# A change to a kernel

A Trainium2 kernel in raw Bass. Each change is traced through the code before it is run; then its result is given, and at the end why.

## The inputs

From the reference program:

~~~python
D_MODEL = 1024
BATCH = 1
SEQ = 256
DEPTH = 1
HEAD_DIM = 64
N_FOX_HEADS = 8
N_DSA_HEADS = 8
N_IDX_HEADS = 4
IDX_DIM = 64
TOPK_MAX = 256
Q_BLOCK = 128
N_BUCKETS = 32
MAX_DISTANCE = 128
D_FF = 4 * D_MODEL
EPS = 1e-6
FOX_W = N_FOX_HEADS * HEAD_DIM
DSA_W = N_DSA_HEADS * HEAD_DIM
SPLIT_SIZES = [
    FOX_W, FOX_W, FOX_W,
    N_FOX_HEADS,
    DSA_W, DSA_W, DSA_W,
    N_IDX_HEADS * IDX_DIM,
    IDX_DIM,
    N_IDX_HEADS,
    D_MODEL, D_MODEL,
]
D_IN = int(sum(SPLIT_SIZES))
SPLIT_POINTS = [int(v) for v in np.cumsum(SPLIT_SIZES)[:-1]]
DEPTH_2 = 2
CHUNK = 64
MEM_LEN = 256
N_A_LAYERS = DEPTH_2 // 2
N_B_LAYERS = DEPTH_2 - N_A_LAYERS
MEM_HEADS = 4
MEM_HEAD_DIM = 64
MEM_W = MEM_HEADS * MEM_HEAD_DIM
MAIN_W = D_MODEL - MEM_W
CONV_W = MAIN_W
CONV_K = 3
DIFF_HEAD_DIM = 64
DIFF_HEADS = MAIN_W // (2 * DIFF_HEAD_DIM)
DIFF_QK = DIFF_HEADS * DIFF_HEAD_DIM
ROPE_DIM = DIFF_HEAD_DIM // 4
ROPE_THETA = 500000.0
D_FF_2 = 4 * D_MODEL
SUBLN_EPS = 1e-5
def setup_inputs(seed=0):
    out = dict(first_inputs(seed))
    for name, value in second_inputs(seed + 1).items():
        if name != "x":
            out[name + "_2"] = value
    return out
def setup_inputs(seed=0):
    import zlib
    import numpy as np
    out = dict(_drawn_inputs(seed))
    spreads = {}
    factors = {'g_norm1': 3.106,
     'b_forget': 4.674,
     'g_norm2': 2.995,
     'norm_mlp_2': 4.221,
     'b_q_norm_2': 8.0,
     'b_lam_2': 3.909,
     'b_subln_2': 8.0,
     'kv_norm_2': 6.675,
     'k_norm_2': 8.0,
     'mem_norm_2': 8.0,
     'mem_q_norm_2': 8.0,
     'mem_k_norm_2': 8.0}
    for name, (base, spread) in spreads.items():
        noise = np.random.default_rng([zlib.crc32(name.encode()), seed]).standard_normal(out[name].shape)
        drawn = base * np.exp(spread * noise) if base else spread * noise
        out[name] = __import__('jax').numpy.asarray(drawn.astype(out[name].dtype))
    for name, factor in factors.items():
        out[name] = (out[name] * factor).astype(out[name].dtype)
    return out
~~~

## The kernel

This version passes the check below. Parts that the changes do not touch are left out, as marked.

~~~python
from contextlib import ExitStack
import numpy as np
import concourse.bass as bass
from concourse import mybir
F32 = mybir.dt.float32
F32R = mybir.dt.float32r
ALU = mybir.AluOpType
ACT = mybir.ActivationFunctionType
AX = mybir.AxisListType
P = 128
T = 256
TT = T // P
D = 1024
KT = D // P
HD = 64
HEADS = 8
IDX_HEADS = 4
TOPK = T // 4
FF = 4 * D
MEM_HEADS = 4
MEM_W = MEM_HEADS * HD
MAIN_W = D - MEM_W
CT = MAIN_W // P
DIFF_HEADS = MAIN_W // (2 * HD)
EPS = 1e-6
SUBLN_EPS = 1e-5
LAM_INIT = 0.8 - 0.6 * float(np.exp(-0.3 * 1))
MASKED = -1e30
PICKED = -3e38
C_QF, C_KF, C_VF, C_F = 0, 512, 1024, 1536
C_QD, C_KD, C_VD = 1544, 2056, 2568
C_QI, C_KI, C_WI = 3080, 3336, 3400
C_GF, C_GD = 3404, 4428
V_C, V_ADA, V_G1, V_G2, V_GF, V_MIX, V_MLP, V_KV, V_MEM = 0, 8, 56, 64, 72, 80, 96, 112, 120
V_CONV, V_SUBLN, V_BQ, V_K, V_MQ, V_MK = 128, 146, 147, 148, 149, 151
V_COLUMNS = 153
RING = 4
PARTS_RING = 3
AHEAD = 2
FF_STEPS = FF // 512
ADA_UNITS = 24
ADA_FIRST = 8
ADA_PE, ADA_DVE, ADA_POOL = (0, 4, 6), (1, 3, 5, 7), (2, *range(ADA_FIRST, ADA_UNITS))
ADA_LATE = {**{6 + 2 * i: ADA_FIRST + i for i in range(12)}, **{36 + 4 * i: 20 + i for i in range(4)}}
LOAD_LAG, COLUMNS_LAG = 2, 3
EARLY_COLUMNS = len(ADA_DVE) + 1
def plan_loads():
    early = ["w0", "a0", "a1", "a2", "w1", "a3", "w2", "a4", "a5", "w3", "a6", "a7", "w4"]
    order = [(what[0], int(what[1:])) for what in early]
    for n in range(5, N_UNITS):
        order.append(("w", n))
        if n - LOAD_LAG in ADA_LATE:
            order.append(("a", ADA_LATE[n - LOAD_LAG]))
    return order
def plan_units(w):
    units = []
    def n_unit(name, src, col, user, pieces=None):
        cols = src.rearrange("(k p) n -> p k n", p=P)
        pieces = pieces or [(0, col, 256)]
        units.append(("N", name, [(at, cols[:, :, c:c + width]) for at, c, width in pieces], user))
    def k_unit(name, src, row, col, user=None):
        rows = src[row:row + 512, col:col + 512].rearrange("(k p) n -> p k n", p=P)
        units.append(("K", name, [(0, rows)], user))
    def mlp(name, up, down):
        for j in range(FF_STEPS + 1):
            if j < FF_STEPS:
                n_unit(f"{name}.up", up, 512 * j, "a")
                n_unit(f"{name}.up", up, 512 * j + 256, "a")
            if j >= 1:
                k_unit(f"{name}.down", down, 512 * (j - 1), 0)
                k_unit(f"{name}.down", down, 512 * (j - 1), 512)
    for l in range(2):
        n_unit(f"mem{l}.k", w["w_mem_kv"][l], 0, "a")
        n_unit(f"mem{l}.v", w["w_mem_kv"][l], MEM_W, "a")
    w_in = w["w_in"]
    n_unit("idx.k", w_in, 0, "a", [(0, C_KI, 64), (64, C_KI, 128), (192, C_F, 64)])
    n_unit("idx.q", w_in, C_QI, "a")
    for c in (C_QF, C_KF, C_VF):
        n_unit("fox", w_in, c, "a")
        n_unit("fox", w_in, c + 256, "a")
    for i in range(4):
        n_unit("gate.fox", w_in, C_GF + 256 * i, "a")
    for c in (C_QD, C_KD, C_VD):
        n_unit("dsa", w_in, c, "a")
        n_unit("dsa", w_in, c + 256, "a")
    for i in range(4):
        n_unit("gate.dsa", w_in, C_GD + 256 * i, "a")
    for name in ("w_branch_fox", "w_branch_dsa"):
        k_unit("branch", w[name], 0, 0)
        k_unit("branch", w[name], 0, 512)
    for i in range(4):
        n_unit("out", w["w_out"], 256 * i, "v")
    mlp("mlp0", w["w_mlp1"], w["w_mlp2"])
    a_in = w["a_w_in"][0]
# ... lines 95 to 110 left out
    return units
N_MEM, N_IDX, N_FOX, N_GF, N_DSA, N_GD, N_BR, N_OUT, N_MLP0 = 0, 4, 6, 12, 16, 22, 26, 30, 34
N_QM0, N_CONV, N_O0, N_MLP1, N_K, N_Q, N_V, N_O1, N_MLP2 = 66, 67, 76, 80, 112, 115, 119, 122, 126
N_UNITS = 158
MISC = (["sum0", "sum1", "qk.mem0", "row", "qk.mem1", "wi"] + [f"fox{g}" for g in range(4)]
# ... lines 116 to 119 left out
POWERS = [m for m in MISC if m[:3] in ("sum", "qk.")]
POWERS.insert(POWERS.index("sum3") + 1, "sum4")
QK_NORMS = [m for m in MISC if m.startswith("qk.")]
ROPES = [m for m in MISC if m.startswith("rope.")]
SPREAD = POWERS
# ... lines 125 to 129 left out
    def __init__(self):
        self.n = 0
    def up(self, k=1):
        self.n += k
        return self.n
# ... lines 135 to 148 left out
    for base in (0, HD):
# ... lines 150 to 164 left out
def two_blocks(nc, x, mem, w, vectors, tables, out):
    units = plan_units(w)
    assert len(units) == N_UNITS
    loads = plan_loads()
    slot_of = {n: n % RING for n in range(N_UNITS)}
    value_of, slot_count = {}, [0] * RING
    for n in range(N_UNITS):
        slot_count[n % RING] += 16 * len(units[n][2])
        value_of[n] = slot_count[n % RING]
    lin_bank, before, evac_value = [], [], []
    emptied, order = {"a": 0, "v": 0}, []
# ... lines 176 to 193 left out
    with ctx:
        def sb(name, shape, dt=F32):
            return ctx.enter_context(nc.sbuf_tensor(name, shape, dt))
        def sem(name):
            return ctx.enter_context(nc.semaphore(name))
        w_raw = sb("w_raw", [P, RING, 2048])
        w_hi = sb("w_hi", [P, PARTS_RING, 2048], F32R)
        w_lo = sb("w_lo", [P, PARTS_RING, 2048], F32R)
        ada_raw = sb("ada_raw", [P, 2, 2048])
        xT = sb("xT", [P, KT, T])
# ... lines 204 to 217 left out
        mem_v = sb("mem_v", [P, 2, TT, MEM_W])
# ... lines 219 to 228 left out
        def flat(t, a, b):
            return t[:, a:b, :].rearrange("p a n -> p (a n)")
# ... lines 231 to 247 left out
        S_WI, S_MAX, S_NMAX, S_SUM, S_INV, S_DOT, S_LAM, S_NLAM = 8, 16, 20, 24, 32, 36, 38, 40
        S_DMAX, S_DNMAX, S_DSUM, S_DINV, S_OSS, S_ORSTD = 44, 52, 60, 68, 76, 80
        bank = [ctx.enter_context(nc.psum_tensor(f"bank{i}", [P, 512], F32)) for i in range(8)]
        lin, acc, ps_ada, ps_misc = bank[0:2], bank[2:6], bank[6], bank[7]
        bias_dram = nc.dram_tensor("bias_rows", (HEADS, 384), F32, kind="Internal").ap()
        raw_full = [sem(f"raw_full{s}") for s in range(RING)]
        ada_full = [sem(f"ada_full{s}") for s in range(4)]
        consts_in, vec_in, x_in, small_in = (sem(s) for s in ("consts_in", "vec_in", "x_in", "small_in"))
# ... lines 256 to 278 left out
        CAUSAL_BLOCKS, CAUSAL_SPAN = [(0, 0, 0), (1, 0, 128), (1, 1, 256)], [(0, 128), (128, 384)]
        FULL_BLOCKS, FULL_SPAN = [(0, 0, 0), (0, 1, 128), (1, 0, 256), (1, 1, 384)], [(0, 256), (256, 512)]
        def ada_tiles(a):
            raw = ada_early[a % 4] if a < ADA_FIRST else ada_raw[:, a % 2, :]
            return raw.rearrange("p (k n) -> p k n", k=KT)
        def ada_slot(a):
            return a % 4 if a < ADA_FIRST else 2 * (a % 2)
        def ada_loaded(a):
            if a < ADA_FIRST:
                return 16 * (a // 4 + 1)
            return 16 * (2 + (a - ADA_FIRST) // 2 + 1)
        def pool_turn(a):
            return ADA_POOL.index(a)
        def up_unit(n0, step):
            return n0 + (4 * step - 2 if step else 0)
        def down_unit(n0, step):
            return n0 + min(4 + 4 * step, 30)
        block = ctx.enter_context(nc.Block())
        @block.sync
        def _(sp):
            def slot_view(n, at, width):
                slot = w_raw[:, slot_of[n], :]
                if units[n][0] == "N":
                    return slot.rearrange("p (k n) -> p k n", k=KT)[:, :, at:at + width]
                return slot.rearrange("p (k n) -> p k n", k=4)
            position = {what: i for i, what in enumerate(loads)}
            def load_unit(n):
                if n >= RING:
                    sp.wait_ge(lo_w, n - RING + 1)
                for at, src in units[n][2]:
                    sp.dma_start(slot_view(n, at, src.shape[-1]), src).then_inc(raw_full[slot_of[n]], 16)
            def load_ada(a):
                if a in (4, 8, 9):
                    sp.wait_ge(ada_used, {4: 1, 8: 2, 9: 3}[a])
                elif a in (5, 7):
                    sp.wait_ge(ada_vector, (a - 3) // 2)
                elif a == 6:
                    sp.wait_ge(ada_part_sum, 1)
                elif a > 9:
                    sp.wait_ge(ada_part_sum, pool_turn(a - 2) + 1)
                cols = w["w_ada"].rearrange("(k p) n -> p k n", p=P)[:, :, 256 * a:256 * a + 256]
                sp.dma_start(ada_tiles(a), cols).then_inc(ada_full[ada_slot(a)], 16)
            def load(first, last):
                for kind, n in loads[position[first]:position[last] + 1]:
                    (load_unit if kind == "w" else load_ada)(n)
# ... lines 324 to 351 left out
        def _(pe):
            pairs = Count()
            def mm(dst, lhsT, rhs, start, stop):
                return pe.matmul(dst, lhsT, rhs, start=start, stop=stop, skip_group_check=True)
            def into_misc(name):
                if misc_no[name]:
                    pe.wait_ge(misc_read, misc_no[name])
            def start_unit(n):
                pe.wait_ge(lo_w, n + 1)
                if before[n]:
                    user, value = before[n]
                    pe.wait_ge(evac_a if user == "a" else evac_v, value)
            def product(n, hi, lo, first_tile=0, banks=None, start=True, bank_order=False, job=None):
                start_unit(n)
                banks = banks or [lin[lin_bank[n]]]
                kts, nts = (KT, 2) if units[n][0] == "N" else (4, 4)
                wh = w_hi[:, n % PARTS_RING, :].rearrange("p (k n) -> p k n", k=kts)
                wl = w_lo[:, n % PARTS_RING, :].rearrange("p (k n) -> p k n", k=kts)
                order = [(kt, nt) for kt in range(kts) for nt in range(nts)]
                if bank_order:
# ... lines 372 to 388 left out
            def part(n, pair, hi, lo, first=False, last=False, products="hl"):
                wh, wl = (t[:, n % PARTS_RING, :].rearrange("p (k n) -> p k n", k=KT) for t in (w_hi, w_lo))
                which = [(w, x) for w, x, kind in ((wh, hi, "h"), (wl, hi, "h"), (wh, lo, "l")) if kind in products]
                for kt in (2 * pair, 2 * pair + 1):
                    for nt in range(2):
                        for i, (w, x) in enumerate(which):
                            ins = mm(lin[lin_bank[n]][:, nt * T:nt * T + T], w[:, kt, nt * P:nt * P + P], x[:, kt, :],
                                     first and kt % 2 == 0 and nt == 0 and i == 0,
                                     last and kt % 2 == 1 and i == len(which) - 1)
                if last:
                    ins.then_inc(unit_done, 1)
# ... lines 400 to 420 left out
            def in_order(job):
                return [(pair, job + pair) for pair in range(4)]
            def product_tok(n, hi, lo):
                start_unit(n)
                wh = w_hi[:, n % PARTS_RING, :].rearrange("p (k n) -> p k n", k=KT)
                wl = w_lo[:, n % PARTS_RING, :].rearrange("p (k n) -> p k n", k=KT)
                for kt in range(KT):
                    for tt in range(TT):
                        for i, (a, b) in enumerate(((hi, wh), (lo, wh), (hi, wl))):
                            last = mm(lin[lin_bank[n]][:, tt * T:tt * T + T], a[:, kt, tt * P:tt * P + P], b[:, kt, :],
                                      kt == 0 and tt == 0 and i == 0, kt == KT - 1 and i == 2)
                last.then_inc(unit_done, 1)
            def ada_direct(a):
                tiles = ada_tiles(a)
                pe.wait_ge(ada_full[ada_slot(a)], ada_loaded(a))
                pe.wait_ge(vec_in, 16)
                for nt in range(2):
                    for kt in range(KT):
                        last = mm(ps_ada[:, 2 * a + nt:2 * a + nt + 1], tiles[:, kt, nt * P:nt * P + P],
                                  vec[:, V_C + kt:V_C + kt + 1], kt == 0, kt == KT - 1)
                last.then_inc(ada_used, 1)
            def ada_columns(a, part, over):
                for nt in range(2):
                    last = mm(ps_ada[:, 2 * a + nt:2 * a + nt + 1], part[:, nt * P:nt * P + P], over, True, True)
                last.then_inc(ada_done, 1)
            def ada_unit(a):
                pe.wait_ge(ada_part_sum, pool_turn(a) + 1)
                if a == ADA_FIRST:
                    pe.wait_ge(ada_ready, 1)
                ada_columns(a, ada_late[:, pool_turn(a) % 2, :], ones[:, 0:1])
            def ada_behind(n):
                if n - COLUMNS_LAG in ADA_LATE:
                    ada_unit(ADA_LATE[n - COLUMNS_LAG])
            def add_squares(s, q):
                if q == 0:
                    into_misc(f"sum{s}")
                pe.wait_ge(sq_ready, 4 * s + q + 1)
                for i in range(2):
                    for tt in range(TT):
                        last = mm(ps_misc[:, tt:tt + 1], probs[:, q % 2, i * T + tt * P:i * T + tt * P + P], ones[:, 0:1],
                                  q == 0 and i == 0 and tt == 0, q == 3 and i == 1)
                last.then_inc(misc_full if q == 3 else sq_used, 1)
            def spread_sum(s, bank):
                name = f"sum{s}"
                pe.wait_ge(root_ready, power_no[name] + 1)
                if bank is ps_ada:
                    pe.wait_ge(spread_read, spread_no[name])
                for tt in range(TT):
                    at = root_at[name] + tt
                    last = mm(bank[:, tt * P:tt * P + P], root[:, at:at + 1].to_broadcast([P, P]), ident, True, True)
                last.then_inc(spread_full, 1)
            def qk_squares(name, n):
                into_misc("qk." + name)
                pe.wait_ge(evac_a, evac_value[n])
                for tt in range(TT):
                    for a in range(2):
                        c0, at = a * T + tt * P, 4 * tt + 2 * a
                        last = mm(ps_misc[:, at:at + 2], probs[:, qk_no["qk." + name] % 2, c0:c0 + P], head_ones, True, True)
                last.then_inc(misc_full, 1)
            def spread_qk(name, bank):
                name = "qk." + name
                pe.wait_ge(root_ready, power_no[name] + 1)
                if bank is ps_ada:
                    pe.wait_ge(spread_read, spread_no[name])
                for a in range(2):
                    for tt in range(TT):
                        for h in range(2):
                            at = root_at[name] + 4 * tt + 2 * a + h
                            last = mm(bank[HD * h:HD * h + HD, a * T + tt * P:a * T + tt * P + P],
                                      root[:, at:at + 1].to_broadcast([P, HD]), ident, True, True)
                last.then_inc(spread_full, 1)
            def rotate(name, src):
                into_misc("rope." + name)
                pe.wait_ge(qk_normed, qk_no["qk." + name] + 1)
                mm(ps_misc[:, :], perm, src, True, True).then_inc(misc_full, 1)
            def to_T(dst_banks, src, sem_done, wait_q=None):
                for q, dst in enumerate(dst_banks):
                    if wait_q:
                        wait_q(q)
                    for i in range(2):
                        for tt in range(TT):
                            c0 = (2 * q + i) * P
                            last = pe.transpose(dst[:, i * T + tt * P:i * T + tt * P + P], src[:, tt, c0:c0 + P], ident)
                    last.then_inc(sem_done, 1)
            def scores(q_tile, k_tile, span):
                for odd in range(2):
                    base = HD * odd
                    for tt, (c0, c1) in enumerate(span):
                        last = mm(acc[odd][:, c0:c1], q_tile[base:base + HD, tt * P:tt * P + P],
                                  k_tile[base:base + HD, 0:c1 - c0], True, True)
                    last.then_inc(score_mm, 1)
            def attention(name, n_pairs, q_tile, k_tile, values, blocks, span, filler):
                scores(q_tile(0), k_tile(0), span)
                for g in range(n_pairs):
                    filler(g)
                    G = pairs.up() - 1
# ... lines 517 to 536 left out
            def finish_stream(n, hi, lo, s):
                product(n + 2, hi, lo)
                add_squares(s, 0)
                add_squares(s, 1)
                product(n + 3, hi, lo)
                add_squares(s, 2)
                add_squares(s, 3)
# ... lines 544 to 555 left out
            pe.wait_ge(small_in, 48)
            mm(ps_misc[0:HEADS, 0:384], rel[0:33, :], buckets[0:33, :], True, True).then_inc(misc_full, 1)
            ada_direct(4)
            product(2, u_hi, u_lo)
# ... lines 560 to 566 left out
            for n in range(N_IDX, N_GF):
# ... lines 568 to 581 left out
                if n == 6:
                    pe.wait_ge(evac_a, evac_value[5])
                    pe.wait_ge(spread_read, 4)
                    for h in range(IDX_HEADS):
                        base = HD * (h % 2)
                        for tt, (c0, c1) in enumerate(CAUSAL_SPAN):
                            last = mm(acc[h][:, c0:c1], qi[base:base + HD, h // 2, tt * P:tt * P + P],
                                      ki[base:base + HD, 0:c1 - c0], True, True)
                        last.then_inc(idx_mm, 1)
                if n == 8:
# ... lines 592 to 594 left out
                    for h in range(HEADS):
                        last = mm(acc[h // 2][:, (h % 2) * T:(h % 2) * T + T], head_bias[:, h, 0:P], f_cum, True, True)
                        if h % 2:
                            last.then_inc(f_bc, 1)
            def with_ada(n, multiply):
                multiply(n, h_hi, h_lo)
                ada_behind(n)
            pe.wait_ge(f_copied, 4)
            pe.wait_ge(evac_a, evac_value[11])
            attention("fox", 4, lambda g: qk[:, g, :], lambda g: qk[:, 4 + g, :],
                      lambda h, s: v_tok[:, s, h * HD:h * HD + HD], CAUSAL_BLOCKS, CAUSAL_SPAN,
                      lambda g: with_ada(N_GF + g, product))
            with_ada(N_DSA, product)
            pe.wait_ge(misc_read, misc_no["fox3"] + 1)
            to_T(acc[0:2], y_tok, y_turned)
            for n in range(N_DSA + 1, N_GD):
                with_ada(n, product if n < N_DSA + 4 else product_tok)
            pe.wait_ge(fresh_ready, J_DSA)
            pe.wait_ge(evac_a, evac_value[N_GD - 1])
# ... lines 614 to 623 left out
            pe.wait_ge(branch_done, 4)
            product(N_BR + 3, u_hi, u_lo, 4, acc[2:4], bank_order=True)
            ada_behind(N_BR + 3)
            ada_behind(N_BR + 5)
# ... lines 628 to 630 left out
                def up(step):
                    for n in (up_unit(n0, step), up_unit(n0, step) + 1):
                        product(n, h_hi, h_lo)
                        ada_behind(n)
                def down(step):
                    pe.wait_ge(fresh_lo, job_u + 2 * step + 2)
                    for half in range(2):
                        n = down_unit(n0, step) + half
                        product(n, u_hi, u_lo, 4 * (step % 2), acc[2 * half:2 * half + 2], start=step == 0,
                                bank_order=step == FF_STEPS - 1)
                        ada_behind(n)
# ... lines 642 to 651 left out
            for j in range(2):
                for tt in range(TT):
                    last = mm(ps_misc[:, 2 * j + tt:2 * j + tt + 1], sq_sum[:, j, tt * P:tt * P + P], ones[:, 0:1], True, True)
            last.then_inc(misc_full, 1)
            pe.wait_ge(root_ready, power_no["sum4"] + 1)
            pe.wait_ge(spread_read, spread_no["sum3"])
            for j, name in enumerate(("sum3", "sum4")):
                for tt in range(TT):
                    at = root_at[name] + tt
                    last = mm(ps_ada[:, j * T + tt * P:j * T + tt * P + P], root[:, at:at + 1].to_broadcast([P, P]), ident,
                              True, True)
            last.then_inc(spread_full, 2)
            product_two(N_QM0, h_hi, h_lo, in_order(J_H4))
# ... lines 665 to 708 left out
            def values_unit(g):
                product_tok(N_V + 1 + g, h_hi, h_lo)
                if g == 0:
                    spread_qk("q2", ps_ada)
                    rotate("q1", flat(big, 12, 14))
                else:
                    rotate("q2", flat(big, 14, 16))
# ... lines 716 to 719 left out
            def d_scores(h):
                base, odd = HD * (h % 2), h % 2
                for m in range(2):
                    for tt, (c0, c1) in enumerate(CAUSAL_SPAN):
                        last = mm(acc[2 * odd + m][:, c0:c1], diff_q[base:base + HD, 3 * m + h // 2, tt * P:tt * P + P],
                                  qk[base:base + HD, 3 * m + h // 2, 0:c1 - c0], True, True)
                last.then_inc(d_score, 1)
            def turn_o(h):
                into_misc(f"oT{h}")
                pe.wait_ge(o_scaled, h + 1)
                for tt in range(TT):
                    last = pe.transpose(ps_misc[:, tt * P:tt * P + P], y_tok[:, tt, (h % 2) * P:(h % 2) * P + P], ident)
                last.then_inc(misc_full, 1)
# ... lines 733 to 737 left out
            for h in range(DIFF_HEADS):
# ... lines 739 to 758 left out
                if h in (1, 2):
                    start_unit(N_O1 + h - 1)
                    pe.wait_ge(fresh_lo, J_YM1 + 1)
                    part(N_O1 + h - 1, 3, u_hi, u_lo, first=True)
                if h in (4, 5):
                    pe.wait_ge(fresh_lo, J_DIFF + 1)
# ... lines 765 to 773 left out
            for m in range(2):
                part(N_O1 + m, 2, u_hi, u_lo, last=True, products="l")
            finish_stream(N_O1, u_hi, u_lo, 7)
            mlp(N_MLP2, 7, J_H7, J_MLP2)
        @block.scalar
        def _(act):
            def link(ins):
                ins.then_inc(chain_a, 1)
                act.wait_ge(chain_a, 1)
            def scale_ada(a):
                tiles = ada_tiles(a)
                act.wait_ge(ada_full[ada_slot(a)], ada_loaded(a))
                for k in range(KT):
                    last = act.activation(tiles[:, k, :], tiles[:, k, :], ACT.Copy, scale=vec[:, V_C + k:V_C + k + 1])
                last.then_inc(ada_scaled, 1)
            def split_w(n, late=False):
                if n >= N_UNITS:
                    return
                act.wait_ge(raw_full[slot_of[n]], value_of[n])
                if n >= PARTS_RING:
                    act.wait_ge(unit_done, n - PARTS_RING + 1)
                act.activation(w_hi[:, n % PARTS_RING, :], w_raw[:, slot_of[n], :], ACT.Copy).then_inc(hi_w, 1)
                if n in ADA_LATE and not late:
                    scale_ada(ADA_LATE[n])
            def split_h(job, hi, tile, free=None):
                act.wait_ge(fresh_ready, job + 1)
                if free:
                    act.wait_ge(unit_done, free)
                act.activation(flat(hi, tile, tile + 2), fresh[:, job % 2, :], ACT.Copy).then_inc(fresh_hi, 1)
            def evac(n, dst, func=ACT.Copy, scale=1.0):
                act.wait_ge(unit_done, n + 1)
                act.activation(dst, lin[lin_bank[n]][:, :], func, scale=scale).then_inc(evac_a, 1)
            def evac_qk(name, n, dst):
                act.wait_ge(unit_done, n + 1)
                act.activation(dst, lin[lin_bank[n]][:, :], ACT.Copy)
                i = qk_no["qk." + name]
                if i >= 2:
                    act.wait_ge(misc_full, misc_no[QK_NORMS[i - 2]] + 1)
                act.activation(probs[:, i % 2, :], lin[lin_bank[n]][:, :], ACT.Square).then_inc(evac_a, 1)
            def square_pair(s, q, src):
                if q >= 2:
                    act.wait_ge(sq_used, 3 * s + q - 1)
                elif s:
                    act.wait_ge(misc_full, misc_no[f"sum{s - 1}"] + 1)
                act.activation(probs[:, q % 2, :], src, ACT.Square).then_inc(sq_ready, 1)
            def square_x(s):
                for q in range(4):
                    act.wait_ge(xt_ready, 4 * (s - 2) + q + 1)
                    square_pair(s, q, flat(xT, 2 * q, 2 * q + 2))
            def exps(G, span, from_bank=False):
                for odd in range(2):
                    h = 2 * G + odd
                    act.wait_ge(score_max, h + 1)
                    if from_bank and h >= 2:
                        act.wait_ge(turned, h - 1)
                    for tt, (c0, c1) in enumerate(span):
                        at = 2 * odd + tt
                        last = act.activation(probs[:, odd, c0:c1], (acc[odd] if from_bank else probs[:, odd, :])[:, c0:c1],
                                              ACT.Exp, bias=stat[:, S_NMAX + at:S_NMAX + at + 1],
                                              accum_out=stat[:, S_SUM + 4 * (G % 2) + at:S_SUM + 4 * (G % 2) + at + 1])
                    last.then_inc(exp_done, 1)
            def copy_turned(name, g, G, width):
                before_me = misc_no[f"{name}{g}"]
                for odd in range(2):
                    h = 2 * G + odd
                    act.wait_ge(turned, h + 1)
                    if g >= 1:
                        act.wait_ge(misc_full, before_me)
                    act.activation(probsT[:, odd, 0:width], acc[2 + odd][:, 0:width], ACT.Copy).then_inc(turned_copied, 1)
            def sigmoid_unit(n, tile):
                evac(n, flat(big, tile, tile + 2), ACT.Tanh, 0.5)
            for q in range(4):
                act.wait_ge(mem_in[q // 2], 16)
                square_pair(0, q, flat(memT, 2 * q, 2 * q + 2))
            act.wait_ge(x_in, 16)
            for q in range(4):
                square_pair(1, q, flat(xT, 2 * q, 2 * q + 2))
            split_w(0)
            for q in range(4):
                split_h(J_MEM + q, u_hi, 2 * q)
            split_w(1)
            act.wait_ge(misc_full, misc_no["sum1"] + 1)
            evac_qk("mem0", 0, flat(mem_k[:, 0], 0, 2))
            scale_ada(2)
            split_w(2)
            evac(1, flat(mem_v[:, 0], 0, 2))
            split_w(3)
            evac_qk("mem1", 2, flat(mem_k[:, 1], 0, 2))
            split_w(4)
            for q in range(4):
                split_h(J_H1 + q, h_hi, 2 * q)
            split_w(5)
            evac(3, flat(mem_v[:, 1], 0, 2))
            split_w(6)
            act.wait_ge(unit_done, 5)
            act.activation(ki, lin[lin_bank[4]][:, 0:T], ACT.Copy)
            act.activation(f_raw, lin[lin_bank[4]][:, T:2 * T], ACT.Copy).then_inc(evac_a, 1)
            split_w(7)
            evac(5, v_tok[:, 0, :], scale=HD ** -0.5)
            act.wait_ge(f_in, 1)
            link(act.activation(f_low[64:64 + HEADS, :], f_low[64:64 + HEADS, :], ACT.Exp))
            act.activation(f_low[64:64 + HEADS, :], f_low[64:64 + HEADS, :], ACT.Ln, bias=1.0).then_inc(f_ln, 1)
            split_w(8)
            evac(6, flat(qk, 0, 2), scale=HD ** -0.5)
            act.wait_ge(misc_full, misc_no["qk.mem1"] + 1)
            for h in range(IDX_HEADS):
                act.wait_ge(idx_mm, h + 1)
                if h >= 2:
                    act.wait_ge(idx_added, h - 1)
                act.activation(probs[:, h % 2, 0:384], acc[h][:, 0:384], ACT.Relu).then_inc(idx_relu, 1)
            split_w(9)
            evac(7, flat(qk, 2, 4), scale=HD ** -0.5)
            split_w(10)
            evac(8, flat(qk, 4, 6))
            for q in range(4):
                act.wait_ge(f_bc, 4)
                act.activation(head_bias[:, 2 * q:2 * q + 2, 128:384], acc[q][:, :].rearrange("p (h s) -> p h s", h=2),
                               ACT.Copy, scale=-1.0).then_inc(f_copied, 1)
            split_w(11)
            evac(9, flat(qk, 6, 8))
            for n in (10, 11):
                split_w(n + AHEAD)
                act.wait_ge(unit_done, n + 1)
                c0 = 256 * (n - 10)
                act.activation(v_tok[:, :, c0:c0 + 256], lin[lin_bank[n]][:, :].rearrange("p (t c) -> p t c", t=TT),
                               ACT.Copy).then_inc(evac_a, 1)
            act.wait_ge(bias_out, 16)
            for g in range(4):
                exps(G_FOX + g, CAUSAL_SPAN)
                split_w(N_GF + g + AHEAD, late=True)
                copy_turned("fox", g, G_FOX + g, 384)
                sigmoid_unit(N_GF + g, 2 * g)
                if N_GF + g + AHEAD in ADA_LATE:
                    scale_ada(ADA_LATE[N_GF + g + AHEAD])
            split_w(N_DSA + AHEAD, late=True)
            act.wait_ge(misc_full, misc_no["fox3"] + 1)
            evac(N_DSA, flat(qk, 0, 2), scale=HD ** -0.5)
            for q in range(2):
                split_h(J_FOX + q, u_hi, 2 * q)
            scale_ada(ADA_LATE[N_DSA + AHEAD])
            for i in range(1, 4):
                split_w(N_DSA + i + AHEAD)
                evac(N_DSA + i, flat(qk, 2 * i, 2 * i + 2), scale=HD ** -0.5 if i < 2 else 1.0)
            for i in range(4, 6):
                n = N_DSA + i
                split_w(n + AHEAD)
                act.wait_ge(unit_done, n + 1)
                c0 = 256 * (i - 4)
                act.activation(v_tok[:, :, c0:c0 + 256], lin[lin_bank[n]][:, :].rearrange("p (t c) -> p t c", t=TT),
                               ACT.Copy).then_inc(evac_a, 1)
            for g in range(4):
                exps(G_DSA + g, CAUSAL_SPAN)
                split_w(N_GD + g + AHEAD)
                copy_turned("dsa", g, G_DSA + g, 384)
                sigmoid_unit(N_GD + g, 8 + 2 * g)
            split_w(N_BR + AHEAD)
            split_w(N_BR + 1 + AHEAD)
            for q in range(2):
                split_h(J_DSA + q, u_hi, 4 + 2 * q)
            split_w(N_BR + 2 + AHEAD)
            for q in range(4):
                if q == 2:
                    split_w(N_BR + 3 + AHEAD)
                split_h(J_MERGED + q, h_hi, 2 * q)
            for i in range(4):
                split_w(N_OUT + i + AHEAD)
                act.wait_ge(xt_ready, i + 1)
                square_pair(2, i, flat(xT, 2 * i, 2 * i + 2))
            for q in range(4):
                split_h(J_H2 + q, h_hi, 2 * q)
            def mlp(n0, job_u):
                def split_u(job):
                    step = job // 2
                    free = down_unit(n0, step - 2) + 2 if step >= 2 else None
                    split_h(job_u + job, u_hi, 2 * (job % 4), free)
                def up_step(step):
                    for half in range(2):
                        n, job = up_unit(n0, step) + half, 2 * step + half
                        split_w(n + AHEAD)
                        if half:
                            split_u(job - 1)
                        act.wait_ge(unit_done, n + 1)
                        act.wait_ge(fresh_lo, job_u + job - 1)
                        act.activation(fresh[:, half, :], lin[lin_bank[n]][:, :], ACT.Relu).then_inc(evac_a, 1)
                def down_step(step):
                    for half in range(2):
                        split_w(down_unit(n0, step) + half + AHEAD)
                        if half == 0 and step < FF_STEPS - 1:
                            split_u(2 * step + 3)
                up_step(0)
                split_u(1)
                for step in range(1, FF_STEPS):
                    up_step(step)
                    down_step(step - 1)
                down_step(FF_STEPS - 1)
# ... lines 969 to 988 left out
            for g in range(2):
                exps(G_M0 + g, FULL_SPAN, from_bank=True)
                split_w(N_CONV + 3 + g + AHEAD)
                copy_turned("mem0.", g, G_M0 + g, 512)
# ... lines 993 to 1020 left out
            def evac_v_unit(i):
                act.wait_ge(unit_done, N_V + i + 1)
                act.activation(diff_v[:, :, 256 * i:256 * i + 256],
                               lin[lin_bank[N_V + i]][:, :].rearrange("p (t c) -> p t c", t=TT), ACT.Copy).then_inc(evac_a, 1)
# ... lines 1025 to 1027 left out
            for g in range(2):
                exps(G_M1 + g, FULL_SPAN, from_bank=True)
                split_w(N_V + 1 + g + AHEAD)
                evac_v_unit(1 + g)
                copy_turned("mem1.", g, G_M1 + g, 512)
            def d_exps(h):
                act.wait_ge(d_max, h + 1)
                for m in range(2):
                    p = head_bias[:, 2 * (h % 2) + m, :]
                    for tt, (c0, c1) in enumerate(CAUSAL_SPAN):
                        at = 4 * (h % 2) + 2 * m + tt
                        last = act.activation(p[:, c0:c1], p[:, c0:c1], ACT.Exp, bias=stat[:, S_DNMAX + at:S_DNMAX + at + 1],
                                              accum_out=stat[:, S_DSUM + at:S_DSUM + at + 1])
                last.then_inc(d_exp, 1)
# ... lines 1042 to 1070 left out
            def split_h(job, lo, hi, tile):
                pool.wait_ge(fresh_hi, job + 1)
                pool.tensor_tensor(flat(lo, tile, tile + 2), fresh[:, job % 2, :], flat(hi, tile, tile + 2).bitcast(F32),
                                   ALU.subtract).then_inc(fresh_lo, 1)
            def power(name):
                pool.wait_ge(misc_read, misc_no[name] + 1)
                at, width = root_at[name], 2 if name.startswith("sum") else 8
                pool.tensor_tensor(root[:, at:at + width], root[:, at:at + width],
                                   minus_half[:, 0:1].to_broadcast([P, width]), ALU.pow).then_inc(root_ready, 1)
            def cos_part(name, src):
                i = rope_no["rope." + name]
                pool.wait_ge(qk_normed, qk_no["qk." + name] + 1)
                if i >= 2:
                    pool.wait_ge(rope_done, i - 1)
                for a in range(2):
                    last = pool.tensor_tensor(rope_cosines[:, i % 2, a * T:a * T + T], src[:, a * T:a * T + T], cosT, ALU.mult)
                last.then_inc(rope_cos, 1)
            chain = Count()
            def link(ins):
                ins.then_inc(chain_g, 1)
                pool.wait_ge(chain_g, chain.up())
            def ada_unit(a):
                tiles, turn = ada_tiles(a), pool_turn(a)
                pool.wait_ge(ada_scaled, turn + 1)
                for half in (4, 2):
                    link(pool.tensor_tensor(tiles[:, 0:half, :], tiles[:, 0:half, :], tiles[:, half:2 * half, :], ALU.add))
                if turn >= 2:
                    pool.wait_ge(ada_done, EARLY_COLUMNS + turn - 2)
                pool.tensor_tensor(ada_late[:, turn % 2, :], tiles[:, 0, :], tiles[:, 1, :], ALU.add).then_inc(ada_part_sum, 1)
# ... lines 1100 to 1137 left out
            def norm(s, job=None):
                power(f"sum{s}")
                if job is not None:
                    for q in range(4):
                        split_h(job + q, h_lo, h_hi, 2 * q)
            def mlp(job_u):
                for i in range(2 * FF_STEPS):
                    split_h(job_u + i, u_lo, u_hi, 2 * (i % 4))
                    if job_u == J_MLP0 and i in (1, 3, 5, 7):
                        ada_unit(20 + i // 2)
# ... lines 1148 to 1193 left out
        def _(dve):
            chain, halves = Count(), Count()
            def link(ins):
                ins.then_inc(chain_v, 1)
                dve.wait_ge(chain_v, chain.up())
            def split_w(n):
                if n >= N_UNITS:
                    return
                dve.wait_ge(hi_w, n + 1)
                dve.tensor_tensor(w_lo[:, n % PARTS_RING, :], w_raw[:, slot_of[n], :], w_hi[:, n % PARTS_RING, :].bitcast(F32),
                                  ALU.subtract).then_inc(lo_w, 1)
            def ada_unit(a):
                tiles, part = ada_tiles(a), ada_part[:, ADA_DVE.index(a), :]
                dve.wait_ge(ada_full[ada_slot(a)], ada_loaded(a))
                link(dve.tensor_scalar(part, tiles[:, 0, :], vec[:, V_C:V_C + 1], None, ALU.mult))
                for k in range(1, KT):
                    last = dve.scalar_tensor_tensor(out=part, in0=tiles[:, k, :], scalar=vec[:, V_C + k:V_C + k + 1], in1=part,
                                                    op0=ALU.mult, op1=ALU.add)
                    if k < KT - 1:
                        link(last)
                last.then_inc(ada_vector, 1)
            def from_misc(name):
                dve.wait_ge(misc_full, misc_no[name] + 1)
            def mean_square(name, eps=EPS):
                from_misc(name)
                width, count = (2, D) if name.startswith("sum") else (8, HD)
                dve.tensor_scalar(root[:, root_at[name]:root_at[name] + width], ps_misc[:, 0:width], 1.0 / count, eps,
                                  ALU.mult, ALU.add).then_inc(misc_read, 1)
            def fresh_slot(job):
                if job >= 2:
                    dve.wait_ge(fresh_lo, job - 1)
                return fresh[:, job % 2, :]
# ... lines 1226 to 1239 left out
            def rstd_read():
                dve.drain().then_inc(spread_read, 1)
            def qk_scale(name, dst, gain, bank):
                dve.wait_ge(spread_full, spread_no["qk." + name] + 1)
                dve.scalar_tensor_tensor(out=dst, in0=dst, scalar=vec[:, gain:gain + 1], in1=bank[:, :],
                                         op0=ALU.mult, op1=ALU.mult).then_inc(qk_normed, 1)
                rstd_read()
            def rope_add(name, dst):
                from_misc("rope." + name)
                for a in range(2):
                    last = dve.tensor_tensor(rope_sin[:, a * T:a * T + T], ps_misc[:, a * T:a * T + T], sinT, ALU.mult)
                last.then_inc(misc_read, 1)
                dve.wait_ge(misc_read, misc_no["rope." + name] + 1)
                i = rope_no["rope." + name]
                dve.wait_ge(rope_cos, i + 1)
                dve.tensor_tensor(dst, rope_sin, rope_cosines[:, i % 2, :], ALU.add).then_inc(rope_done, 1)
# ... lines 1256 to 1273 left out
            def attended(name, g, G, y_free=None):
                s0 = S_SUM + 4 * (G % 2)
                dve.wait_ge(exp_done, 2 * G + 2)
                link(dve.reciprocal(stat[:, S_INV:S_INV + 4], stat[:, s0:s0 + 4]))
                from_misc(f"{name}{g}")
                for odd in range(2):
                    for tt in range(TT):
                        at, c0 = 2 * odd + tt, (2 * g + odd) * HD
                        last = dve.tensor_scalar(y_tok[:, tt, c0:c0 + HD], ps_misc[:, at * HD:at * HD + HD],
                                                 stat[:, S_INV + at:S_INV + at + 1], None, ALU.mult)
                last.then_inc(misc_read, 1)
            def y_copy(job, bank_no, y_no):
                dve.wait_ge(y_turned, y_no)
                dve.tensor_copy(fresh_slot(job), acc[bank_no][:, :]).then_inc(fresh_ready, 1)
# ... lines 1288 to 1311 left out
            dve.wait_ge(ada_ready, 1)
            link(dve.scalar_tensor_tensor(out=gs[:, 0, :], in0=ada[:, 8:16], scalar=1.0, in1=vec[:, V_G1:V_G1 + 8],
                                          op0=ALU.add, op1=ALU.mult))
            dve.wait_ge(spread_full, spread_no["sum1"] + 1)
            normed(J_H1, gs[:, 0, :], acc[3], ada[:, 0:8])
            rstd_read()
            split_w(4)
            mean_square("qk.mem1")
            split_w(5)
            split_w(6)
            qk_scale("mem0", flat(mem_k[:, 0], 0, 2), V_MK, acc[1])
            qk_scale("mem1", flat(mem_k[:, 1], 0, 2), V_MK + 1, acc[2])
            z, low = idx[64:64 + HEADS, 0:T], f_low[64:64 + HEADS, :]
            dve.wait_ge(evac_a, evac_value[4])
            dve.wait_ge(small_in, 48)
            link(dve.tensor_scalar(z, f_raw[64:64 + HEADS, :], rel[64:64 + HEADS, 0:1], None, ALU.add))
            link(dve.tensor_scalar(low, z, -1.0, None, ALU.mult))
            dve.tensor_tensor(low, low, z, ALU.min).then_inc(f_in, 1)
            split_w(7)
            from_misc("wi")
            for tt in range(TT):
                last = dve.tensor_scalar(stat[:, S_WI + 4 * tt:S_WI + 4 * tt + 4], ps_misc[:, tt * P:tt * P + 4],
                                         IDX_HEADS ** -0.5, None, ALU.mult)
            last.then_inc(misc_read, 1)
            dve.wait_ge(f_ln, 1)
            link(dve.scalar_tensor_tensor(out=z, in0=z, scalar=0.0, in1=low, op0=ALU.min, op1=ALU.subtract))
            dve.tensor_tensor_scan(f_cum[64:64 + HEADS, :], ones[64:64 + HEADS, 0:1].to_broadcast([HEADS, T]), z, 0.0,
                                   ALU.mult, ALU.add).then_inc(f_ready, 1)
            dve.wait_ge(f_ready, 1)
            split_w(8)
            for h in range(IDX_HEADS):
                dve.wait_ge(idx_relu, h + 1)
                if h:
                    dve.wait_ge(idx_added, h)
                for tt, (c0, c1) in enumerate(CAUSAL_SPAN):
                    wi = stat[:, S_WI + 4 * tt + h:S_WI + 4 * tt + h + 1]
                    if h == 0:
                        dve.wait_ge(misc_read, misc_no["wi"] + 1)
                        last = dve.tensor_scalar(idx[:, c0:c1], probs[:, 0, c0:c1], wi, None, ALU.mult)
                    else:
                        last = dve.scalar_tensor_tensor(out=idx[:, c0:c1], in0=probs[:, h % 2, c0:c1], scalar=wi,
                                                        in1=idx[:, c0:c1], op0=ALU.mult, op1=ALU.add)
                last.then_inc(idx_added, 1)
            dve.wait_ge(idx_added, IDX_HEADS)
            dve.tensor_tensor(idx[:, 0:P], idx[:, 0:P], causal, ALU.add)
            link(dve.tensor_tensor(idx[:, 2 * P:3 * P], idx[:, 2 * P:3 * P], causal, ALU.add))
            def pick_eight():
                for tt, (c0, c1) in enumerate(CAUSAL_SPAN):
                    last = dve.max(top8[:, tt, :], idx[:, c0:c1])
                link(last)
                for tt, (c0, c1) in enumerate(CAUSAL_SPAN):
                    last = dve.match_replace(out=idx[:, c0:c1], in_to_replace=top8[:, tt, :], in_values=idx[:, c0:c1],
                                             imm_value=PICKED)
                link(last)
            pick_eight()
            for n in range(9, 14):
                split_w(n)
                pick_eight()
            dve.wait_ge(fox_bias, 1)
            def sigmoid(n, tile):
                dve.wait_ge(evac_a, evac_value[n])
                gate = flat(big, tile, tile + 2)
                dve.tensor_scalar(gate, gate, 0.5, 0.5, ALU.mult, ALU.add)
            for g in range(4):
                maxima(G_FOX + g, CAUSAL_SPAN, G_FOX)
                split_w(N_GF + g + AHEAD)
                if g < 2:
                    pick_eight()
                if g == 2:
                    dve.tensor_scalar(idx[:, :], idx[:, :], PICKED, MASKED, ALU.not_equal, ALU.mult).then_inc(picked, 1)
                attended("fox", g, G_FOX + g)
                sigmoid(N_GF + g, 2 * g)
            split_w(N_DSA + AHEAD)
            for q in range(2):
                y_copy(J_FOX + q, q, q + 1)
            for i in range(1, 6):
                split_w(N_DSA + i + AHEAD)
            dve.wait_ge(dsa_bias, 1)
            for g in range(4):
                maxima(G_DSA + g, CAUSAL_SPAN, G_DSA)
                split_w(N_GD + g + AHEAD)
                attended("dsa", g, G_DSA + g)
                sigmoid(N_GD + g, 8 + 2 * g)
            for half in range(2):
                split_w(N_BR + half + AHEAD)
                dve.wait_ge(unit_done, N_BR + half + 1)
                for q in (2 * half, 2 * half + 1):
                    gate = flat(big, 2 * q, 2 * q + 2)
                    dve.tensor_tensor(gate, gate, acc[q][:, :], ALU.mult).then_inc(branch_done, 1)
            for q in range(2):
                y_copy(J_DSA + q, q, 2 + q + 1)
            for half in range(2):
                split_w(N_BR + 2 + half + AHEAD)
                if half == 0:
                    dve.wait_ge(unit_done, N_BR + 2 + 1)
                for q in (2 * half, 2 * half + 1):
                    if q == 2:
                        dve.wait_ge(half_done, halves.up())
                    if q == 3:
                        dve.wait_ge(unit_done, N_BR + 3 + 1)
                    gate = flat(big, 8 + 2 * q, 8 + 2 * q + 2)
                    link(dve.tensor_tensor(gate, gate, acc[q][:, :], ALU.mult))
                    dve.tensor_tensor(fresh_slot(J_MERGED + q), gate, flat(big, 2 * q, 2 * q + 2), ALU.add)\
                        .then_inc(fresh_ready, 1)
            dve.wait_ge(ada_done, EARLY_COLUMNS + 20 - ADA_FIRST)
            link(dve.tensor_tensor(ada[:, 16:40], ps_ada[:, 16:40], vec[:, V_ADA + 16:V_ADA + 40], ALU.add))
            dve.scalar_tensor_tensor(out=gs[:, 1, :], in0=ada[:, 32:40], scalar=1.0, in1=vec[:, V_G2:V_G2 + 8],
                                     op0=ALU.add, op1=ALU.mult)
            for i in range(4):
                n = N_OUT + i
                if i < 3:
# ... lines 1423 to 1438 left out
                def up_step(step):
                    for half in range(2):
                        n = up_unit(n0, step) + half
                        split_w(n + AHEAD)
                        dve.wait_ge(evac_a, evac_value[n])
                        dve.tensor_tensor(fresh[:, half, :], fresh[:, half, :], fresh[:, half, :], ALU.mult)\
                            .then_inc(fresh_ready, 1)
                def down_step(step):
                    for half in range(2):
                        split_w(down_unit(n0, step) + half + AHEAD)
# ... lines 1449 to 1540 left out
            for i in range(3):
# ... lines 1542 to 1546 left out
                dve.drain().then_inc(fresh_ready, 1)
            def residual(n0, ahead, last=True):
                for i in range(4):
                    n = n0 + i
                    if i < 3:
                        split_w(n + ahead)
                    dve.wait_ge(unit_done, n + 1)
                    pair = flat(xT, 2 * i, 2 * i + 2)
                    dve.tensor_tensor(pair, lin[lin_bank[n]][:, :], pair, ALU.add).then_inc(evac_v, 1)
                    dve.drain().then_inc(xt_ready, 1)
                if last:
                    split_w(n0 + 3 + ahead)
# ... lines 1559 to 1642 left out
            def o_copy(h):
                from_misc(f"pv{h}")
                c0 = (h % 2) * P
                for tt in range(TT):
                    last = dve.tensor_copy(y_tok[:, tt, c0:c0 + P], ps_misc[:, tt * P:tt * P + P])
                last.then_inc(misc_read, 1)
                dve.drain().then_inc(o_copied, 1)
            def o_mean(h):
                dve.wait_ge(o_sq, h + 1)
                at = 2 * (h % 2)
                dve.tensor_scalar(stat[:, S_ORSTD + at:S_ORSTD + at + 2], stat[:, S_OSS + at:S_OSS + at + 2], 1.0 / (2 * HD),
                                  SUBLN_EPS, ALU.mult, ALU.add).then_inc(o_var, 1)
            def o_scale(h):
                dve.wait_ge(o_rstd, h + 1)
                c0 = (h % 2) * P
                for tt in range(TT):
                    at = S_ORSTD + 2 * (h % 2) + tt
                    last = dve.tensor_scalar(y_tok[:, tt, c0:c0 + P], y_tok[:, tt, c0:c0 + P], stat[:, at:at + 1], None, ALU.mult)
                last.then_inc(o_scaled, 1)
            def o_take(h):
                job = J_DIFF + h // 2
                from_misc(f"oT{h}")
                dst = fresh_slot(job)[:, (h % 2) * T:(h % 2) * T + T]
                dve.tensor_scalar(dst, ps_misc[:, 0:T], vec[:, V_SUBLN:V_SUBLN + 1], None, ALU.mult).then_inc(misc_read, 1)
                if h % 2:
                    dve.drain().then_inc(fresh_ready, 1)
# ... lines 1669 to 1692 left out
_WEIGHTS = {"w_ada": "w_ada", "w_in": "w_in", "w_branch_fox": "w_branch_fox", "w_branch_dsa": "w_branch_dsa",
            "w_out": "w_out", "w_mlp1": "w_mlp1", "w_mlp2": "w_mlp2", "a_w_in": "a_w_in_2", "b_w_q": "b_w_q_2",
            "w_kv": "w_kv_2", "w_mem_kv": "w_mem_kv_2", "w_o": "w_o_2", "w_up": "w_up_2", "w_down": "w_down_2"}
_VECTORS = {"rel_bias": "rel_bias", "b_forget": "b_forget", "b_lam": "b_lam_2"}
_COLUMNS = ("c", "b_ada", "g_norm1", "g_norm2", "g_final", "norm_mix_2", "norm_mlp_2", "kv_norm_2", "mem_norm_2",
            "a_conv_2", "b_subln_2")
_HEAD_COLUMNS = ("b_q_norm_2", "k_norm_2", "mem_q_norm_2", "mem_k_norm_2")
def kernel(**inputs):
# ... lines 1701 to 1706 left out
    def give(name, a):
        a = _np.ascontiguousarray(a)
        arrays[f"in_{name}"] = a
        return nc.dram_tensor(f"in_{name}", a.shape, _mybir.dt.from_np(a.dtype), kind="ExternalInput").ap()
    def feature_major(a):
        return _np.asarray(a).reshape(T, KT, P).transpose(2, 1, 0)
# ... lines 1713 to 1718 left out
    columns += [_np.tile(_np.asarray(inputs[key]).reshape(-1, HD), (1, 2)) for key in _HEAD_COLUMNS]
    tables["vec"] = give("vec", _np.concatenate(columns, 0).T)
    out = nc.dram_tensor("out_dram", (P, KT, T), _mybir.dt.float32, kind="ExternalOutput").ap()
# ... lines 1722 to 1725 left out
~~~

## The check

Each version is built for the chip and then run in the instruction-level simulator with its race detector on. The run must end, and the outputs must be finite and agree with the reference within bounds. A version can fail by a data race, a semaphore race, a deadlock, NaN or inf, wrong values, a read of memory that it has not written, or a refusal by the build. The simulator fills memory that was never written with NaN and refuses most reads of bytes that still belong to an earlier tile.

## Change 1, to the kernel above

~~~diff
--- before.py
+++ after.py
@@ -34,9 +34,9 @@
 V_C, V_ADA, V_G1, V_G2, V_GF, V_MIX, V_MLP, V_KV, V_MEM = 0, 8, 56, 64, 72, 80, 96, 112, 120
 V_CONV, V_SUBLN, V_BQ, V_K, V_MQ, V_MK = 128, 146, 147, 148, 149, 151
 V_COLUMNS = 153
-RING = 4
-PARTS_RING = 3
-AHEAD = 2
+RING = 2
+PARTS_RING = 4
+AHEAD = 3
 FF_STEPS = FF // 512
 ADA_UNITS = 24
 ADA_FIRST = 8
@@ -890,6 +890,7 @@
                 act.activation(head_bias[:, 2 * q:2 * q + 2, 128:384], acc[q][:, :].rearrange("p (h s) -> p h s", h=2),
                                ACT.Copy, scale=-1.0).then_inc(f_copied, 1)
             split_w(11)
+            split_w(12)
             evac(9, flat(qk, 6, 8))
             for n in (10, 11):
                 split_w(n + AHEAD)
@@ -905,12 +906,11 @@
                 sigmoid_unit(N_GF + g, 2 * g)
                 if N_GF + g + AHEAD in ADA_LATE:
                     scale_ada(ADA_LATE[N_GF + g + AHEAD])
-            split_w(N_DSA + AHEAD, late=True)
+            split_w(N_DSA + AHEAD)
             act.wait_ge(misc_full, misc_no["fox3"] + 1)
             evac(N_DSA, flat(qk, 0, 2), scale=HD ** -0.5)
             for q in range(2):
                 split_h(J_FOX + q, u_hi, 2 * q)
-            scale_ada(ADA_LATE[N_DSA + AHEAD])
             for i in range(1, 4):
                 split_w(N_DSA + i + AHEAD)
                 evac(N_DSA + i, flat(qk, 2 * i, 2 * i + 2), scale=HD ** -0.5 if i < 2 else 1.0)
@@ -1364,7 +1364,8 @@
                                              imm_value=PICKED)
                 link(last)
             pick_eight()
-            for n in range(9, 14):
+            split_w(9)
+            for n in range(10, 15):
                 split_w(n)
                 pick_eight()
             dve.wait_ge(fox_bias, 1)
~~~

### Trace

1. The diff, hunk by hunk.
 - Constants: `RING` goes 4→2 (`w_raw`, `raw_full`), `PARTS_RING` 3→4 (`w_hi`, `w_lo`), `AHEAD` 2→3 (every `split_w(... + AHEAD)` on ACT and DVE).
 - ACT: `split_w(12)` is added after `split_w(11)`.
 - ACT: `split_w(N_DSA + AHEAD)` loses `late=True`, and its `scale_ada(ADA_LATE[N_DSA + AHEAD])` is removed.
 - DVE: `split_w(9)` stands alone and the loop becomes 10..14.

2. Space. One slot is 2048·4 = 8192 bytes per partition. `w_raw` falls from 32768 to 16384, and `w_hi` and `w_lo` each grow from 24576 to 32768. The net change is −16384 + 16384 = 0, so the total stays as it was.

3. Are all units split once and in order? ACT runs 0..11 by literal, then 12, then n=10,11 give 13,14, and the fox groups give 12+g+3 = 15..18. `N_DSA + 3` gives 19, i=1..5 gives 20..24, the dsa groups 25..28, the branches 29..32, the out units 33..36, and the MLP starts with 34+3 = 37. DVE runs up to 8, then 9, 10..14, and 15..18 in fox, after which the same expressions follow. `pick_eight` still runs 1+5+2 = 8 times, which is 64 = TOPK. The printed sequences match.

4. Does a parts slot get overwritten early? `split_w(n)` waits `unit_done` n−4+1 = n−3. Slot n%4 last held unit n−4, whose completion is exactly that count. DVE writes `w_lo` after `hi_w` n+1, so it inherits the wait. At n=30 the wait is 27. The old 29 also waited 27, so the PE-side distance at each `+ AHEAD` place is unchanged.

5. Does a raw slot get overwritten, or do its increments mix? Unit n+2 uses the same slot and semaphore, and SP waits `lo_w` n+1 first. That increment follows DVE's read of `w_raw`, which follows `hi_w` n+1, which follows ACT's wait for `value_of[n]`. `value_of` is accumulated with `n % RING`, including the three pieces of unit 4. No later DMA can feed an earlier wait, so both orders hold.

6. The tighter load chain: w(n) now needs DVE's split of n−2. ACT at stage s splits s+3 and needs DVE's split of s+1, issued at DVE stage s−2. For g=0 in fox, `split_w(15)` needs w15, hence `lo_w` 14, met in the DVE loop. That closes.

7. Does `scale_ada` inside `split_w` stall ACT on itself? For key n the ada load sits behind w(n+2), needing `lo_w` n+1, which is DVE's split of n. ACT issues the `hi_w` increment before `scale_ada`, so DVE must reach that split without later ACT work.
 - n=6: a8 is behind w8, needing `lo_w` 7. DVE runs 4, `mean_square("qk.mem1")`, 5, 6. Unit 2's evacuation is already behind ACT.
 - n=8: w10 needs `lo_w` 9. `f_ln` is issued before ACT's `split_w(8)`, and DVE splits 8 before the `idx_relu` waits.
 - n=10: w12 needs `lo_w` 11. All four relus are done, and DVE reaches 10 after `pick_eight`.
 - n=12, the new line: w14 needs `lo_w` 13, and DVE's loop reaches 12. Its `unit_done` 9 was met by `evac(8)`. `evac(9)` is delayed, but nothing DVE does before its split of 12 needs it.
 - n=14: w16 needs `lo_w` 15, and the DVE loop ends at 14, before `fox_bias`.

8. The `ada_part_sum` side. a11 needs a count of 3, from Pool unit 9 with `ada_done` 5. a12 needs 4, from unit 10 with `ada_done` 6, and PE gives the sixth behind unit 9. a13 needs 5, from unit 11 with `ada_done` 7, given behind unit 11. Pool's surrounding order lies in the left-out lines. If unit 11 stood behind `picked`, ACT at g=1 would stall, but no printed line puts it there.

9. Fox late forms. At g=1, `split_w(16, late=True)` is followed by `scale_ada(13)` after `sigmoid_unit`. DVE has passed maxima(1), since ACT's exps needed `score_max`, and goes straight to `split_w(16)`. At g=3 key 18 is alike. Key 14 has `late=False` in the n=11 trip and so is scaled once. Is 19 a key? The keys are even, so removing the late call avoids a missing key and loses no scale.

10. DSA. Key 20 at i=1 needs DVE 20, after `y_copy`, whose inputs come from PE after unit 16. Key 24 at i=5 needs DVE 16+5+3 = 24, just before the `dsa_bias` wait. Keys 26 and 28 fall at g=1 and g=3 after exps, and DVE's split directly follows the same maxima.

11. Out units. Key 36 now falls in the ACT out loop at i=3, before `square_pair(2, 3)`. a20 is behind w38, needing `lo_w` 37, which is DVE's split of 36. The printed `if i < 3:` defers that split, and its place is in the left-out lines. Were it behind `mean_square("sum2")`, ACT and DVE would wait on each other for ever. The printed `residual` helper puts the same deferred split directly after its loop, before any norm. That would be safe, but it is not proof for this loop.

12. MLP0. Key 40 is at `up_step(1)` half 1, and DVE splits 40 at the same half, after evac 36. Key 44 is at `up_step(2)` half 1 and needs Pool unit 20, which follows job 1, already split by ACT. Key 48 at `up_step(3)` needs unit 21 after job 3, which `down_step(0)` splits. At the end, `n >= N_UNITS` returns on both engines.

13. Start-up. w2 now waits `lo_w` 1 ahead of a4 and a5, and w3 waits `lo_w` 2 ahead of a6 and a7. The printed ACT order is `split_w(0)`, `split_w(1)`, `scale_ada(2)`, `split_w(2)`, which fits: a6 needs only `ada_part_sum` 1, fed after both hi splits. PE's `ada_direct(4)` comes after the "row" product, which follows unit 0's norm squares in `MISC`. A cycle would need DVE's unit 5 before `split_w(0)` or unit 7 before `split_w(1)`. That DVE order, and SP's placing of the x loads, are in the left-out lines.

14. Weighing. Every printed hazard closes: slots by `lo_w` and `unit_done`, counts by `value_of`, and splits in matching order with the ada keys rehandled consistently. The riskiest new dependence is ACT's key 36 wait on DVE's deferred split, with the DVE start-up order next. Both would be deadlocks, and neither follows from printed lines. The riskiest new access is unit n+2's load into `w_raw`, closed by `sp.wait_ge(lo_w, n - RING + 1)`. The forecast is a pass, with deadlock as the alternative.

Verdict before the run: it passes the check (chance of passing: 66 in 100).

### Result

The version passed the check. It also gave the right result on a Trainium2 chip.

## Why change 1 passed

A near version was refused by the build:

~~~text
AssertionError: ran out of SBUF while allocating tensor mem_v (dt.float32[128, 2, 2, 256]); need 4096B, have 2400B (base=226944, top=229344)
  line 1724, in kernel: two_blocks(nc, x, mem, w, vectors, tables, out)
  line 218, in two_blocks: mem_v = sb("mem_v", [P, 2, TT, MEM_W])
  line 196, in sb: return ctx.enter_context(nc.sbuf_tensor(name, shape, dt))
~~~

From that version to this one:

~~~diff
--- before.py
+++ after.py
@@ -35,5 +35,5 @@
 V_CONV, V_SUBLN, V_BQ, V_K, V_MQ, V_MK = 128, 146, 147, 148, 149, 151
 V_COLUMNS = 153
-RING = 3
+RING = 2
 PARTS_RING = 4
 AHEAD = 3
@@ -907,10 +907,9 @@
                 if N_GF + g + AHEAD in ADA_LATE:
                     scale_ada(ADA_LATE[N_GF + g + AHEAD])
-            split_w(N_DSA + AHEAD, late=True)
+            split_w(N_DSA + AHEAD)
             act.wait_ge(misc_full, misc_no["fox3"] + 1)
             evac(N_DSA, flat(qk, 0, 2), scale=HD ** -0.5)
             for q in range(2):
                 split_h(J_FOX + q, u_hi, 2 * q)
-            scale_ada(ADA_LATE[N_DSA + AHEAD])
             for i in range(1, 4):
                 split_w(N_DSA + i + AHEAD)
~~~

Three buffers move together, so the space sum is the easiest thing to break. One slot of 2048 float32 is 8192 bytes per partition. The kernel before the change used 4 + 3 + 3 = 10 slots in `w_raw`, `w_hi` and `w_lo`, or 81920 bytes. This version uses 2 + 4 + 4 = 10, the same total.

The near version had `RING = 3` with `PARTS_RING = 4`: 11 slots, 90112 bytes. Its message gives need 4096B, have 2400B at base=226944 for `mem_v`. One slot fewer moves that base to 218752, leaving 10592 bytes below the top. `RING = 2` therefore clears that refusal.

A ring of two stays ordered through `sp.wait_ge(lo_w, n - RING + 1)`. Unit n loads only after DVE has split unit n−2, and DVE's split follows ACT's through `hi_w`. The parts ring is held by `act.wait_ge(unit_done, n - PARTS_RING + 1)`, and `value_of` is counted with the same `RING`.

The rule that decides is the builder's SBUF limit, from the message, together with these waits, from the code. The near version also kept `ADA_LATE[N_DSA + AHEAD]`, whose index 19 is not a key. Allocation failed before that lookup, so its failure is not run.

The trace in hindsight. The forecast was right. Step 2 decided it against the near version: the net change in space is zero. Steps 3, 4, 5 and 7 carry the ordering, and step 9 correctly finds that 19 is not a key of `ADA_LATE`. Steps 8, 11 and 13 rested partly on left-out lines: Pool's order, the place of DVE's deferred `split_w(36)`, and the start-up order. The result settles that none of these deadlocks in the simulator, and the chip run ended with the right result too.

To carry over. When a ring depth is traded against a lookahead, add up all buffers of the rings in bytes, then check that each reuse wait and each table indexed with the lookahead still fits the new constants.
